# Front phase: folding the query latent's short second feature chunk into one stacked hi/lo matmul operand, with the semaphore counts, fills and DVE order adjusted

A Trainium2 kernel in raw Bass, reviewed for correctness before it was run.

## The reference

~~~python
import jax, jax.numpy as jnp
from jax import lax
import numpy as np
D_MODEL = 1024
BATCH = 1
SEQ = 2048
DEPTH = 1
CHUNK = 64
N_MEM = 256
ROPE_THETA = 10000.0
EPS = 1e-6
NEG = -1e30
SWA_HEADS = 8
SWA_KV_HEADS = 2
SWA_GROUP = SWA_HEADS // SWA_KV_HEADS
SWA_HEAD_DIM = 64
SWA_WINDOW = 128
SWA_WIN_CHUNKS = SWA_WINDOW // CHUNK
MLA_HEADS = 4
MLA_Q_RANK = 192
MLA_KV_RANK = 128
MLA_NOPE_DIM = 64
MLA_ROPE_DIM = 32
MLA_QK_DIM = MLA_NOPE_DIM + MLA_ROPE_DIM
MLA_V_DIM = 64
MLA_QBLOCK = 128
MEM_HEADS = 4
MEM_HEAD_DIM = 64
COL_SWA_Q = SWA_HEADS * SWA_HEAD_DIM
COL_SWA_K = SWA_KV_HEADS * SWA_HEAD_DIM
COL_SWA_V = SWA_KV_HEADS * SWA_HEAD_DIM
COL_MLA_Q = MLA_Q_RANK
COL_MLA_KV = MLA_KV_RANK
COL_MLA_KR = MLA_ROPE_DIM
COL_MEM_Q = MEM_HEADS * MEM_HEAD_DIM
COL_SIZES = (COL_SWA_Q, COL_SWA_K, COL_SWA_V, COL_MLA_Q, COL_MLA_KV, COL_MLA_KR, COL_MEM_Q)
D_IN = sum(COL_SIZES)
SPLIT_POINTS = tuple(int(v) for v in np.cumsum(COL_SIZES)[:-1])
MIX_WIDTH = SWA_HEADS * SWA_HEAD_DIM + MLA_HEADS * MLA_V_DIM + MEM_HEADS * MEM_HEAD_DIM
D_FF = 4 * D_MODEL
kernel_name = "hybrid_swa_mla_memxattn_block"
def rms_norm(x, g):
    xf = x.astype(jnp.float32)
    y = xf * lax.rsqrt(jnp.mean(xf * xf, axis=-1, keepdims=True) + EPS)
    return (y * g.astype(jnp.float32)).astype(x.dtype)
def rope_tables(seq, dim):
    inv = 1.0 / (ROPE_THETA ** (jnp.arange(0, dim, 2, dtype=jnp.float32) / dim))
    ang = jnp.arange(seq, dtype=jnp.float32)[:, None] * inv[None, :]
    return jnp.cos(ang), jnp.sin(ang)
def apply_rope(x, cos, sin):
    d2 = x.shape[-1] // 2
    x1, x2 = x[..., :d2], x[..., d2:]
    c = cos[None, :, None, :]
    s = sin[None, :, None, :]
    return jnp.concatenate([x1 * c - x2 * s, x2 * c + x1 * s], axis=-1).astype(x.dtype)
def swa_sink_attention(q, k, v, sinks):
    B, S = q.shape[0], q.shape[1]
    nC = S // CHUNK
    W = SWA_WIN_CHUNKS
    qc = q.reshape(B, nC, CHUNK, SWA_KV_HEADS, SWA_GROUP, SWA_HEAD_DIM)
    pad = ((0, 0), ((W - 1) * CHUNK, 0), (0, 0), (0, 0))
    kp = jnp.pad(k, pad).reshape(B, nC + W - 1, CHUNK, SWA_KV_HEADS, SWA_HEAD_DIM)
    vp = jnp.pad(v, pad).reshape(B, nC + W - 1, CHUNK, SWA_KV_HEADS, SWA_HEAD_DIM)
    kb = jnp.concatenate([kp[:, j:j + nC] for j in range(W)], axis=2)
    vb = jnp.concatenate([vp[:, j:j + nC] for j in range(W)], axis=2)
    s = jnp.einsum('bnqhgd,bnkhd->bnhgqk', qc, kb).astype(jnp.float32) * (SWA_HEAD_DIM ** -0.5)
    key_chunk = jnp.arange(nC)[:, None] - (W - 1) + jnp.arange(W * CHUNK)[None, :] // CHUNK
    valid = (key_chunk >= 0)[None, :, None, None, None, :]
    s = jnp.where(valid, s, NEG)
    sink = sinks.astype(jnp.float32).reshape(SWA_KV_HEADS, SWA_GROUP)[None, None, :, :, None, None]
    m = jnp.maximum(jnp.max(s, axis=-1, keepdims=True), sink)
    p = jnp.exp(s - m)
    denom = jnp.sum(p, axis=-1, keepdims=True) + jnp.exp(sink - m)
    o = jnp.einsum('bnhgqk,bnkhd->bnqhgd', (p / denom).astype(v.dtype), vb)
    return o.reshape(B, S, SWA_HEADS * SWA_HEAD_DIM)
def mla_attention(q, k, v):
    B, S = q.shape[0], q.shape[1]
    nQB = S // MLA_QBLOCK
    scale = MLA_QK_DIM ** -0.5
    key_chunk = jnp.arange(S) // CHUNK
    q_blocks = q.reshape(B, nQB, MLA_QBLOCK, MLA_HEADS, MLA_QK_DIM).transpose(1, 0, 2, 3, 4)
    q_chunks = (jnp.arange(S) // CHUNK).reshape(nQB, MLA_QBLOCK)
    def block(args):
        qb, qch = args
        s = jnp.einsum('bqhd,bkhd->bhqk', qb, k).astype(jnp.float32) * scale
        mask = key_chunk[None, :] <= qch[:, None]
        s = jnp.where(mask[None, None], s, NEG)
        p = jax.nn.softmax(s, axis=-1)
        return jnp.einsum('bhqk,bkhd->bqhd', p.astype(v.dtype), v)
    o = lax.map(block, (q_blocks, q_chunks))
    return o.transpose(1, 0, 2, 3, 4).reshape(B, S, MLA_HEADS * MLA_V_DIM)
def memory_attention(q, k, v):
    B, S = q.shape[0], q.shape[1]
    s = jnp.einsum('bqhd,bkhd->bhqk', q, k).astype(jnp.float32) * (MEM_HEAD_DIM ** -0.5)
    p = jax.nn.softmax(s, axis=-1)
    o = jnp.einsum('bhqk,bkhd->bqhd', p.astype(v.dtype), v)
    return o.reshape(B, S, MEM_HEADS * MEM_HEAD_DIM)
def setup_inputs(seed: int = 0) -> dict:
    key = jax.random.key(seed)
    ks = jax.random.split(key, 24)
    f32 = jnp.float32
    def w(k, shape, fan_in):
        return jax.random.normal(k, shape, f32) * (fan_in ** -0.5)
    def gain(k, shape):
        return 1.0 + 0.02 * jax.random.normal(k, shape, f32)
    L = DEPTH
    return {
        "x": jax.random.normal(ks[0], (BATCH, SEQ, D_MODEL), f32),
        "mem": jax.random.normal(ks[1], (BATCH, N_MEM, D_MODEL), f32),
        "g_attn": gain(ks[2], (L, D_MODEL)),
        "w_in": w(ks[3], (L, D_MODEL, D_IN), D_MODEL),
        "swa_q_norm": gain(ks[4], (L, SWA_HEAD_DIM)),
        "swa_k_norm": gain(ks[5], (L, SWA_HEAD_DIM)),
        "swa_sinks": 0.5 * jax.random.normal(ks[6], (L, SWA_HEADS), f32),
        "mla_q_a_norm": gain(ks[7], (L, MLA_Q_RANK)),
        "mla_w_uq": w(ks[8], (L, MLA_Q_RANK, MLA_HEADS * MLA_QK_DIM), MLA_Q_RANK),
        "mla_kv_a_norm": gain(ks[9], (L, MLA_KV_RANK)),
        "mla_w_ukv": w(ks[10], (L, MLA_KV_RANK, MLA_HEADS * (MLA_NOPE_DIM + MLA_V_DIM)), MLA_KV_RANK),
        "mla_q_norm": gain(ks[11], (L, MLA_QK_DIM)),
        "mla_k_norm": gain(ks[12], (L, MLA_QK_DIM)),
        "mem_norm": gain(ks[13], (L, D_MODEL)),
        "mem_w_kv": w(ks[14], (L, D_MODEL, 2 * MEM_HEADS * MEM_HEAD_DIM), D_MODEL),
        "mem_q_norm": gain(ks[15], (L, MEM_HEAD_DIM)),
        "mem_k_norm": gain(ks[16], (L, MEM_HEAD_DIM)),
        "w_o": w(ks[17], (L, MIX_WIDTH, D_MODEL), MIX_WIDTH),
        "g_ffn": gain(ks[18], (L, D_MODEL)),
        "w_ff1": w(ks[19], (L, D_MODEL, D_FF), D_MODEL),
        "w_ff2": w(ks[20], (L, D_FF, D_MODEL), D_FF),
    }
def reference(x, mem, g_attn, w_in, swa_q_norm, swa_k_norm, swa_sinks, mla_q_a_norm, mla_w_uq,
              mla_kv_a_norm, mla_w_ukv, mla_q_norm, mla_k_norm, mem_norm, mem_w_kv, mem_q_norm,
              mem_k_norm, w_o, g_ffn, w_ff1, w_ff2):
    B, S, _ = x.shape
    cos_a, sin_a = rope_tables(S, SWA_HEAD_DIM)
    cos_r, sin_r = rope_tables(S, MLA_ROPE_DIM)
    for l in range(DEPTH):
        h = rms_norm(x, g_attn[l])
        proj = h @ w_in[l]
        sq, sk, sv, mq_a, mkv_a, mk_r, memq = jnp.split(proj, SPLIT_POINTS, axis=-1)
        qa = rms_norm(sq.reshape(B, S, SWA_HEADS, SWA_HEAD_DIM), swa_q_norm[l])
        ka = rms_norm(sk.reshape(B, S, SWA_KV_HEADS, SWA_HEAD_DIM), swa_k_norm[l])
        va = sv.reshape(B, S, SWA_KV_HEADS, SWA_HEAD_DIM)
        qa = apply_rope(qa, cos_a, sin_a)
        ka = apply_rope(ka, cos_a, sin_a)
        out_a = swa_sink_attention(qa, ka, va, swa_sinks[l])
        qb = (rms_norm(mq_a, mla_q_a_norm[l]) @ mla_w_uq[l]).reshape(B, S, MLA_HEADS, MLA_QK_DIM)
        kv = (rms_norm(mkv_a, mla_kv_a_norm[l]) @ mla_w_ukv[l]).reshape(
            B, S, MLA_HEADS, MLA_NOPE_DIM + MLA_V_DIM)
        k_nope, vb = kv[..., :MLA_NOPE_DIM], kv[..., MLA_NOPE_DIM:]
        k_rope = jnp.broadcast_to(mk_r[:, :, None, :], (B, S, MLA_HEADS, MLA_ROPE_DIM))
        kb = jnp.concatenate([k_nope, k_rope], axis=-1)
        qb = rms_norm(qb, mla_q_norm[l])
        kb = rms_norm(kb, mla_k_norm[l])
        qb = jnp.concatenate([qb[..., :MLA_NOPE_DIM],
                              apply_rope(qb[..., MLA_NOPE_DIM:], cos_r, sin_r)], axis=-1)
        kb = jnp.concatenate([kb[..., :MLA_NOPE_DIM],
                              apply_rope(kb[..., MLA_NOPE_DIM:], cos_r, sin_r)], axis=-1)
        out_b = mla_attention(qb, kb, vb)
        mkv = rms_norm(mem, mem_norm[l]) @ mem_w_kv[l]
        km, vm = jnp.split(mkv, 2, axis=-1)
        km = rms_norm(km.reshape(B, N_MEM, MEM_HEADS, MEM_HEAD_DIM), mem_k_norm[l])
        vm = vm.reshape(B, N_MEM, MEM_HEADS, MEM_HEAD_DIM)
        qm = rms_norm(memq.reshape(B, S, MEM_HEADS, MEM_HEAD_DIM), mem_q_norm[l])
        out_m = memory_attention(qm, km, vm)
        mixed = jnp.concatenate([out_a, out_b, out_m], axis=-1)
        x = x + mixed @ w_o[l]
        hf = rms_norm(x, g_ffn[l])
        x = x + jnp.square(jax.nn.relu(hf @ w_ff1[l])) @ w_ff2[l]
    return x
_drawn_inputs = setup_inputs
def setup_inputs(seed=0):
    import zlib
    import numpy as np
    out = dict(_drawn_inputs(seed))
    spreads = {}
    factors = {'g_attn': 8.0,
     'swa_q_norm': 8.0,
     'swa_k_norm': 8.0,
     'swa_sinks': 8.0,
     'mla_q_a_norm': 8.0,
     'mla_kv_a_norm': 8.0,
     'mla_q_norm': 8.0,
     'mla_k_norm': 8.0,
     'mem_norm': 8.0,
     'mem_q_norm': 8.0,
     'mem_k_norm': 8.0,
     'g_ffn': 9.482}
    for name, (base, spread) in spreads.items():
        noise = np.random.default_rng([zlib.crc32(name.encode()), seed]).standard_normal(out[name].shape)
        drawn = base * np.exp(spread * noise) if base else spread * noise
        out[name] = __import__('jax').numpy.asarray(drawn.astype(out[name].dtype))
    for name, factor in factors.items():
        out[name] = (out[name] * factor).astype(out[name].dtype)
    return out
~~~

## The kernel before

This version passed the check below.

Parts that the change does not touch are left out, as marked.

~~~python
from contextlib import ExitStack
import numpy as np
import concourse.bass as bass
from concourse import mybir
ALU = mybir.AluOpType
ACT = mybir.ActivationFunctionType
AX = mybir.AxisListType
F32 = mybir.dt.float32
F32R = mybir.dt.float32r
P = 128
SEQ, DM, FF = 2048, 1024, 4096
NMEM = 256
KD = DM // P
NT = SEQ // P
CHUNK = 64
EPS = 1e-6
THETA = 10000.0
SH, SKV, SD = 8, 2, 64
SG = SH // SKV
LH, LQR, LKR, LN, LR, LV = 4, 192, 128, 64, 32, 64
LD = LN + LR
MH, MD = 4, 64
C_K = SH * SD
C_V = C_K + SKV * SD
C_QA = C_V + SKV * SD
C_KVA = C_QA + LQR
C_KR = C_KVA + LKR
C_MQ = C_KR + LR
DIN = C_MQ + MH * MD
CUTS = [(0, C_K), (C_K, C_KVA), (C_KVA, DIN)]
HP = SH // 2
MP = MH // 2
LC = LH * LD // P
VW = 66
ROPE_W = 2 * SD
ROPE_L = 2 * LR
# ... lines 37 to 53 left out
ALONE = {}
# ... lines 55 to 91 left out
UQ = 512
QT = UQ // P
CW = 512
RQ, RL = 5, 3
KP, KR, VR = 3, 3, 4
def rings(nc, ctx, base):
    R = dict(at=base)
# ... lines 99 to 107 left out
    for name, n in (("kp", KP), ("k", KR), ("v", VR), ("q", RQ), ("ql", RL)):
        R[name + "_loaded"] = [ctx.enter_context(nc.semaphore(f"a_{name}_loaded{b}")) for b in range(n)]
    R["front_m_stored"], R["front_lv_stored"] = (ctx.enter_context(nc.semaphore(f"p_{n}_stored")) for n in ("m", "lv"))
    for n in ("l", "mo"):
        R[f"front_{n}_stored"] = [ctx.enter_context(nc.semaphore(f"p_{n}_stored{b}")) for b in range(2)]
    R["q_filled"], R["k_filled"] = (ctx.enter_context(nc.semaphore(f"a_{x}_filled")) for x in "qk")
# ... lines 114 to 138 left out
NE = 4
def early_visits(nc, ctx, A, S, R, x_at):
# ... lines 141 to 143 left out
    def sem(name):
        sems.append(nc.alloc_semaphore(f"e_{name}"))
        return sems[-1]
    KB, HC = 1024, DM // 2
# ... lines 148 to 158 left out
    x_loaded, stored = [sem(f"x_loaded{v}") for v in range(NE)], ctx.enter_context(nc.semaphore("e_stored"))
# ... lines 160 to 229 left out
def opening(nc, c, sb, sem, ident, A, S, W, x, x_loaded, at, xT_hi1, xT_lo1, banks):
    NMT = NMEM // P
    KVW = 2 * MH * MD
    def over(name, shape, offset, dt=F32):
        return nc.alloc_sbuf_tensor_at("m_" + name, shape, dt, offset=offset)
    KB = 1024
# ... lines 236 to 398 left out
                scalar_keys=scalar_keys, vector=vector, vector_weights=vector_weights, vector_keys=vector_keys, tensor=tensor,
                tensor_products=tensor_products, tensor_keys=tensor_keys, weights_ready=weights_ready,
                stores_done=stores_done, keys_read=keys_read)
def front(nc, ctx, ident, A, S, W, R, X, E):
    SCALE = float(SD) ** -0.5
    KEYS = 2 * CHUNK
    NB8 = 2 * HP
    B_PE, R_PE, C_PE, D_PE = 3, 3, 2, 2
    N_ACT, N_POOL, N_DVE = 6, 3, 12
    H_ACT, H_DVE = 7, 5
    L_ACT, L_POOL, L_DVE = 4, 3, 10
    W_DVE, V_POOL = 6, 4
    sems = list(E["sems"])
    with ExitStack() as c:
        def sb(name, shape, dt=F32):
            return c.enter_context(nc.sbuf_tensor("p_" + name, shape, dt))
        def ps(name, shape):
            return c.enter_context(nc.psum_tensor("p_" + name, shape, F32))
        def sem(name):
            sems.append(nc.alloc_semaphore("p_" + name))
# ... lines 419 to 433 left out
        lat = sb("lat", [P, 3, P])
        lq = sb("lq", [P, LH, LD])
        lkv = sb("lkv", [P, LH, LN + LV])
        sq_lq = sb("sq_lq", [P, LH, LD])
        at["lh"] = nc.sbuf_base
        lh = sb("lh", [P, 2, LH, LD])
        lturn = sb("lturn", [P, 2 * LH, LR])
        at["mo"] = nc.sbuf_base
        mo = [sb(f"mo{b}", [P, HP, P]) for b in range(2)]
        m_hi, m_lo = sb("m_hi", [P, MP, P], F32R), sb("m_lo", [P, MP, P], F32R)
        sb("m_room", [P, 2 * MP, P])
        q_st = sb("q_st", [P, 2, SH, CHUNK], F32R)
        q_pair = [[q_st[x * SD:(x + 1) * SD, :, e::2, :].rearrange("d n k q -> d k n q") for e in range(2)] for x in range(2)]
        lat_hi = sb("lat_hi", [P, 3, P], F32R)
        lat_lo = sb("lat_lo", [P, 3, P], F32R)
        sq_lk = sb("sq_lk", [P, LH, LN])
        at["l_hi"] = nc.sbuf_base
        l_hi = [sb(f"l_hi{j}", [P, LC, P], F32R) for j in range(2)]
        l_lo = [sb(f"l_lo{j}", [P, LC, P], F32R) for j in range(2)]
        sb("l_room", [P, 4, P])
        p_hi = sb("p_hi", [P, 2, SH * CHUNK], F32R)
        p_lo = sb("p_lo", [P, 2, SH * CHUNK], F32R)
        lv = sb("lv", [P, LH, 2, VW], F32R)
        k_hi = [sb(f"k_hi{b}", [P, SKV, 3, CHUNK], F32R) for b in range(2)]
        k_lo = [sb(f"k_lo{b}", [P, SKV, 3, CHUNK], F32R) for b in range(2)]
# ... lines 459 to 462 left out
        g_qk = sb("g_qk", [P, SH + SKV, SD])
        g_lat = sb("g_lat", [P, 2, LD])
        g_up = sb("g_up", [P, 3])
        uq_hi = sb("uq_hi", [P, 2, LH * LD], F32R)
        uq_lo = sb("uq_lo", [P, 2, LH * LD], F32R)
        ukv_hi = sb("ukv_hi", [P, LH * (LN + LV)], F32R)
        ukv_lo = sb("ukv_lo", [P, LH * (LN + LV)], F32R)
        consts = sb("consts", [P, 32])
        stat_x = [sb(f"stat_x{b}", [P, 4]) for b in range(2)]
        stat = sb("stat", [P, 16])
        kr_sum = sb("kr_sum", [P, 2])
        kr = sb("kr", [P, 2, LR])
        stat_l = sb("stat_l", [P, 2, LH])
        sink_raw = sb("sink_raw", [P, SH])
        sink = sb("sink", [P, NB8])
        tops = sb("tops", [P, NB8])
        sums = sb("sums", [P, NB8])
        prob = sb("prob", [P, NB8, KEYS + 2])
        last_hi, last_lo = ([nc.alloc_sbuf_tensor_at(f"p_last_{x}{j}", [P, LC, P], F32R, offset=at["proj"] + (2 * j + e) * 2048)
                             for j in range(2)] for e, x in enumerate(("hi", "lo")))
        pP = [ps(f"pP{j}", [P, 512]) for j in range(2)]
        pG = ps("pG", [P, 1024])
        pB = ps("pB", [P, 512])
        pC = ps("pC", [P, 512])
        pD = ps("pD", [P, 1024])
        q_turned = [pG[e * SD:(e + 1) * SD, 0:HP * P].rearrange("d (k n q) -> d k n q", k=HP, n=2) for e in range(2)]
        turned_view = [p[:, :].rearrange("p (k q) -> p k q", q=P) for p in (pG, pD)]
        key_view = [pD[0:MD, b * 512:(b + 1) * 512].rearrange("d (h q) -> d h q", q=P) for b in range(2)]
        y_bank = [p[:, :] for p in pP]
        O = opening(nc, c, sb, sem, ident, A, S, W, x, X["loaded"], at, xT_hi[1], xT_lo[1],
                    (turned_view, (pB[:, :], pC[:, :]), key_view))
        gains_loaded, sink_loaded, sink_made = sem("gains_loaded"), sem("sink_loaded"), sem("sink_made")
        x_loaded = X["loaded"]
        tab_s_loaded = [sem(f"tab_s_loaded{b}") for b in range(2)]
        tab_l_loaded = [sem(f"tab_l_loaded{b}") for b in range(2)]
        up_loaded, g_up_loaded = sem("up_loaded"), sem("g_up_loaded")
        up_hi, up_lo = sem("up_hi"), sem("up_lo")
        const_made, first_tops = sem("const_made"), sem("first_tops")
        x_squared, x_rms = sem("x_squared"), sem("x_rms")
        x_turned, x_hi_done, x_lo_done = sem("x_turned"), sem("x_hi_done"), sem("x_lo_done")
        projected = sem("projected")
        n_act, n_pool, n_dve = sem("n_act"), sem("n_pool"), sem("n_dve")
        lat_made = sem("lat_made")
        kr_kept, v_split = sem("kr_kept"), sem("v_split")
        r_turned, m_turned = sem("r_turned"), sem("m_turned")
        h_act, h_dve = sem("h_act"), sem("h_dve")
# ... lines 509 to 521 left out
                if s == 0 and prepare:
                    prepare()
            for s in range(6, NT):
                body(0, s)
            drain(*(tile_at(0, n) for n in range(NT - 3, NT)))
        def first(t):
            return not t.reg and t.n == 0
        def next_of(t):
            return t.n + 1 if t.reg else min(t.n + 1, NT - 1)
        FILLS = 15
        UP = ((P, LH * LD), (LQR - P, LH * LD), (LKR, LH * (LN + LV)))
        up_raw = [x[:, :, :].rearrange("p h d -> p (h d)") for x in (lq, sq_lq, lkv)]
        up_his = (uq_hi[:, 0, :], uq_hi[:, 1, :], ukv_hi[:, :])
        up_los = (uq_lo[:, 0, :], uq_lo[:, 1, :], ukv_lo[:, :])
        with nc.Block() as block:
            @block.sync
            def _(sp):
                def span(t):
                    return bass.ds(t.n * P, P)
# ... lines 541 to 550 left out
                O["sync"](sp)
                for k, (r, w) in enumerate(UP):
                    src = A["mla_w_uq"][0, k * P:k * P + r, :] if k < 2 else A["mla_w_ukv"][0]
                    sp.dma_start(up_raw[k][0:r, :], src).then_inc(up_loaded, 16)
                with nc.allow_non_contiguous_dma(reason="one gain per feature"):
                    for k, (r, w) in enumerate(UP):
                        gain = A["mla_q_a_norm"][0, k * P:k * P + r] if k < 2 else A["mla_kv_a_norm"][0]
                        sp.dma_start(g_up[0:r, k:k + 1], gain.rearrange("(p a) -> p a", a=1)).then_inc(g_up_loaded, 16)
                for dst, src in ((g_lat[:, 0, :], A["mla_q_norm"][0:1, :].broadcast_to([P, LD])),
                                 (g_lat[:, 1, :], A["mla_k_norm"][0:1, :].broadcast_to([P, LD]))):
                    sp.dma_start(dst, src).then_inc(gains_loaded, 16)
                for gain, to in (("swa_q_norm", slice(0, SH)), ("swa_k_norm", slice(SH, SH + SKV))):
# ... lines 563 to 576 left out
                def store_m(t):
# ... lines 578 to 580 left out
                    sp.dma_start(S["q_mem"][1].rearrange("e d k t -> (e d) k t")[:, :, span(t)], m_lo[:, :, :].bitcast(F32)).then_inc(m_stored, 16)
                def store_l(t, hi, lo):
                    for j, dst in enumerate((S["q_mla"], S["k_mla"])):
                        wait(sp, l_hi_done, t.n * 2 + 1 + j)
                        sp.dma_start(dst[0].rearrange("c p t -> p c t")[:, :, span(t)], hi[j][:, :, :].bitcast(F32)).then_inc(l_stored[j], 16)
                        wait(sp, l_lo_done, t.n * 2 + 1 + j)
                        sp.dma_start(dst[1].rearrange("c p t -> p c t")[:, :, span(t)], lo[j][:, :, :].bitcast(F32)).then_inc(l_stored[j], 16)
                def drain(ta, tb, tc):
                    load_tab_l(tc)
# ... lines 590 to 648 left out
            def _(pool):
                O["gpsimd"](pool)
                pool.memset(consts[:, 0:14], 1.0 / SD).then_inc(const_made, 1)
                wait(pool, const_made, 1)
                pool.memset(consts[:, 14:15], 1.0 / LQR).then_inc(const_made, 1)
                wait(pool, const_made, 2)
                pool.memset(consts[:, 15:16], 1.0 / LKR).then_inc(const_made, 1)
                wait(pool, const_made, 3)
                pool.memset(consts[:, 16:32], -0.5).then_inc(const_made, 1)
                wait(pool, const_made, 4)
                pool.memset(lat[:, 1, LQR - P:], 0.0).then_inc(const_made, 1)
                wait(pool, const_made, 5)
                pool.memset(k_hi[0][:, :, 2, :].bitcast(F32), 0.0).then_inc(const_made, 1)
# ... lines 662 to 665 left out
                wait(pool, const_made, 8)
                pool.memset(prob[:, :, KEYS:], 0.0).then_inc(const_made, 1)
                for e in range(2):
                    wait(pool, const_made, 9 + e)
                    pool.memset(lv[:, :, e, LV:].bitcast(F32), 1.0 - e).then_inc(const_made, 1)
                pool.wait_ge(const_made, 11)
                pool.memset(k_lo[0][SD:, :, :, :].bitcast(F32), 0.0).then_inc(const_made, 1)
                pool.wait_ge(const_made, 12)
                pool.memset(k_lo[1][SD:, :, :, :].bitcast(F32), 0.0).then_inc(const_made, 1)
                for e, rest in enumerate((uq_hi, uq_lo)):
                    pool.wait_ge(const_made, 13 + e)
                    pool.memset(rest[LQR - P:, 1, :].bitcast(F32), 0.0).then_inc(const_made, 1)
                wait(pool, const_made, FILLS)
                def prepare():
                    wait(pool, gains_loaded, 16 * 4)
                def head_roots(t, st):
                    wait(pool, n_dve, t.n * N_DVE + 6)
                    st.link(pool.tensor_scalar(stat[:, :], stat[:, :], EPS, 1.0, ALU.add, ALU.mult))
                    st.link(pool.tensor_tensor(stat[:, :], stat[:, :], consts[:, 16:32], ALU.pow))
                def head_gains(t, st):
                    wait(pool, n_dve, t.n * N_DVE + 7)
                    st.link(pool.tensor_tensor(nrm[:, :, :], nrm[:, :, :], g_qk[:, :, :], ALU.mult))
                    st.end()
                def split_values(t):
# ... lines 690 to 692 left out
                    wait(pool, weighed, t.n - 1)
                    own, mix, before = v_own[t.b], v_mix[t.b], v_own[1 - t.b]
                    st.link(pool.tensor_scalar(own[:, 0, :], proj[:, C_V:C_QA], 1.0, 1.0, ALU.mult, ALU.mult))
                    st.link(pool.tensor_tensor(own[:, 1, :], proj[:, C_V:C_QA], own[:, 0, :].bitcast(F32), ALU.subtract))
# ... lines 697 to 699 left out
                    else:
                        st.link(pool.tensor_scalar(mix[CHUNK:, :, :], before[CHUNK:, :, :].bitcast(F32), 1.0, 1.0, ALU.mult, ALU.mult))
                    st.end()
                def scale_probs(t):
# ... lines 704 to 709 left out
                def latent_roots(t, st):
                    wait(pool, l_dve, t.n * L_DVE + 3)
                    flat = stat_l[:, :, :].rearrange("p a h -> p (a h)")
                    st.link(pool.tensor_scalar(flat, flat, 1.0 / LD, EPS, ALU.mult, ALU.add))
                    st.link(pool.tensor_tensor(flat, flat, consts[:, 16:16 + 2 * LH], ALU.pow))
                def latent_gains(t, st):
                    wait(pool, l_dve, t.n * L_DVE + 6)
# ... lines 717 to 770 left out
            def _(ac):
                ac.preload_act_table(ACT.Exp)
                O["scalar"](ac)
                def prepare():
                    O["scalar_keys"](ac)
                    wait(ac, sink_loaded, 16)
                    for n in range(2):
                        for e in range(2):
                            half = slice(e * CHUNK, (e + 1) * CHUNK)
                            ac.activation(sink[half, n * HP:(n + 1) * HP], sink_raw[half, :].rearrange("p (k e) -> p k e", e=2)[:, :, e],
                                          ACT.Copy, scale=1.0 / SCALE).then_inc(sink_made, 1)
                    wait(ac, up_loaded, 16 * 3)
                    wait(ac, g_up_loaded, 16 * 3)
                    for k, (r, w) in enumerate(UP):
                        ac.activation(up_his[k][0:r, :], up_raw[k][0:r, :], ACT.Copy, scale=g_up[0:r, k:k + 1]).then_inc(up_hi, 1)
                def keep(st, t, j):
                    a, z = CUTS[j]
                    src, by = pP[(t.b + j) % 2][:, 0:z - a], stat_x[t.b][:, 2:3]
                    wait(ac, projected, t.n * B_PE + j + 1)
                    st.add(ac.activation(proj[:, a:z], src, ACT.Copy, scale=by))
                    st.add(ac.activation(sq[:, a:z], src, ACT.Square, scale=by))
                def lat_high(t, st, src, turn):
                    wait(ac, r_turned, t.n * R_PE + turn)
                    wait(ac, up_made, t.n * C_PE)
                    st.add(ac.activation(lat_hi[:, :, :], src[:, 0:3 * P].rearrange("p (a q) -> p a q", q=P), ACT.Copy))
                def query_highs(t, st, turn):
                    for e in range(2):
# ... lines 798 to 802 left out
                def keys_taken(t, st):
                    wait(ac, r_turned, t.n * R_PE + 3)
                    src = pB[0:SD, 0:SKV * P].rearrange("d (g n q) -> d g n q", g=SKV, n=2)
                    st.add(ac.activation(k_hi[t.b][0:SD, :, 0:2, :], src, ACT.Copy))
                    st.add(ac.activation(k_hi[1 - t.b][0:SD, :, 2, :], src[:, :, 1, :], ACT.Copy))
# ... lines 808 to 819 left out
                def scale_latents(t, turn):
                    st = Chain(ac, lat_made, t.n, 2)
                    wait(ac, n_pool, t.n * N_POOL + 2)
                    wait(ac, r_turned, (t.n - 1) * R_PE + turn)
                    st.add(ac.activation(lat[:, 0:2, :].rearrange("p a q -> p (a q)")[:, 0:LQR], proj[:, C_QA:C_KVA], ACT.Copy,
                                         scale=stat[:, 14:15]))
                    st.add(ac.activation(lat[:, 2, :], proj[:, C_KVA:C_KR], ACT.Copy, scale=stat[:, 15:16]))
# ... lines 827 to 840 left out
                def take_values(t):
                    wait(ac, lv_stored, 16 * t.n)
                    ac.activation(lv[:, :, 0, 0:LV], pC[:, :].rearrange("p (h d) -> p h d", h=LH)[:, :, LN:], ACT.Copy).then_inc(lv_hi_done, 1)
                def square_keys(t, st):
                    st.add(ac.activation(sq_lk[:, :, :], pC[:, :].rearrange("p (h d) -> p h d", h=LH)[:, :, 0:LN], ACT.Square))
# ... lines 846 to 908 left out
                def body(i, s):
# ... lines 910 to 968 left out
                    if s == NT - 1:
                        t = tile_at(i, s - 1)
                        st = Chain(ac, h_act, t.n, H_ACT)
                        query_highs(t, st, 1)
                        lat_high(t, st, pC, 2)
                        key_highs(t, st)
                    if live(t0, NT):
# ... lines 976 to 981 left out
            def _(dve):
                O["vector"](dve)
                def prepare():
                    O["vector_keys"](dve)
                    wait(dve, const_made, FILLS)
                    wait(dve, g_up_loaded, 16 * 3)
                    for k, (r, w) in enumerate(UP):
                        wait(dve, up_hi, k + 1)
                        dve.scalar_tensor_tensor(out=up_los[k][0:r, :], in0=up_raw[k][0:r, :], scalar=g_up[0:r, k:k + 1],
                                                 in1=up_his[k][0:r, :].bitcast(F32), op0=ALU.mult, op1=ALU.subtract).then_inc(up_lo, 1)
                    wait(dve, gains_loaded, 16 * 4)
                    wait(dve, sink_made, 4)
                def head_sums(t, n):
                    wait(dve, n_act, (t.n + 1) * N_ACT)
                    wait(dve, lat_made, 2 * t.n)
                    n.add(dve.tensor_reduce(stat[:, 0:10], sq[:, 0:C_V].rearrange("p (h d) -> p h d", d=SD), AX.X, ALU.add))
                    n.add(dve.tensor_reduce(stat[:, 10:14], sq[:, C_MQ:].rearrange("p (h d) -> p h d", d=MD), AX.X, ALU.add))
                    n.add(dve.tensor_reduce(stat[:, 14:15], sq[:, C_QA:C_KVA], AX.X, ALU.add))
                    n.add(dve.tensor_reduce(stat[:, 15:16], sq[:, C_KVA:C_KR], AX.X, ALU.add))
                    n.link(dve.tensor_reduce(kr_sum[:, t.b:t.b + 1], sq[:, C_KR:C_MQ], AX.X, ALU.add))
                    n.link(dve.tensor_tensor(stat[:, :], stat[:, :], consts[:, 0:16], ALU.mult))
                def lat_low(t, st, src, after):
                    wait(dve, h_act, t.n * H_ACT + after)
                    st.add(dve.tensor_tensor(lat_lo[:, :, :], src[:, 0:3 * P].rearrange("p (a q) -> p a q", q=P),
                                             lat_hi[:, :, :].bitcast(F32), ALU.subtract))
                def query_low(t, st, after, e):
                    wait(dve, h_act, t.n * H_ACT + after)
                    st.add(dve.tensor_tensor(q_pair[1][e], q_turned[e], q_pair[0][e].bitcast(F32), ALU.subtract))
                def query_lows(t, st, after):
                    for e in range(2):
                        query_low(t, st, after + e, e)
                def key_lows(t, st, after):
                    wait(dve, h_act, t.n * H_ACT + after)
                    src = pB[0:SD, 0:SKV * P].rearrange("d (g n q) -> d g n q", g=SKV, n=2)
                    st.add(dve.tensor_tensor(k_lo[t.b][0:SD, :, 0:2, :], src, k_hi[t.b][0:SD, :, 0:2, :].bitcast(F32), ALU.subtract))
                    st.add(dve.tensor_tensor(k_lo[1 - t.b][0:SD, :, 2, :], src[:, :, 1, :], k_hi[1 - t.b][0:SD, :, 2, :].bitcast(F32), ALU.subtract))
# ... lines 1018 to 1040 left out
                def below_max(t, w):
# ... lines 1042 to 1044 left out
                    w.add(dve.tensor_tensor(prob[:, :, KEYS], sink[:, :], tops[:, :], ALU.subtract))
                def rotate_latents(t):
                    l = Chain(dve, l_dve, t.n, L_DVE)
                    l.k = 6
# ... lines 1049 to 1068 left out
                def prob_sums(t, w):
                    wait(dve, exp_done, t.n + 1)
                    if first(t):
                        dve.memset(prob[:, 0:HP, CHUNK:KEYS], 0.0).then_inc(const_made, 1)
                        wait(dve, const_made, FILLS + 1)
                    wait(dve, scaled, t.n)
                    w.link(dve.tensor_reduce(sums[:, :], prob[:, :, 0:KEYS + 1], AX.X, ALU.add))
                    w.link(dve.reciprocal(sums[:, :], sums[:, :]))
                    w.end()
                def latent_sums(t, l):
# ... lines 1079 to 1081 left out
                    l.link(dve.tensor_tensor(stat_l[:, 1, :], stat_l[:, 1, :], kr_sum[:, t.b:t.b + 1].broadcast_to([P, LH]), ALU.add))
                def latent_low(t, j, src, hi, lo):
                    wait(dve, l_hi_done, t.n * 2 + 1 + j)
                    dve.tensor_tensor(lo[j][:, :, :], src[:, 0:LC * P].rearrange("p (c q) -> p c q", q=P),
                                      hi[j][:, :, :].bitcast(F32), ALU.subtract).then_inc(l_lo_done, 1)
                def mem_low(t, src):
                    wait(dve, m_hi_done, t.n + 1)
# ... lines 1089 to 1098 left out
                def drain(ta, tb, tc):
# ... lines 1100 to 1132 left out
                    row_max(tc, w)
                    rotate_latents(tb)
                    below_max(tc, w)
                    l = Chain(dve, l_dve, tc.n, L_DVE)
                    latent_sums(tc, l)
                    prob_sums(tc, w)
                    E["add"](dve, y_bank[0], 2, 0)
                    latent_low(tb, 0, pC, l_hi, l_lo)
                    E["add"](dve, y_bank[1], 2, 1)
                    latent_low(tb, 1, pD, l_hi, l_lo)
                    norm_latents(tc, l)
                    E["add"](dve, y_bank[0], 3, 0)
                    rotate_latents(tc)
                    prob_low(tc)
                    E["add"](dve, y_bank[1], 3, 1)
                    for j, src in enumerate((pC, pG)):
                        latent_low(tc, j, src, last_hi, last_lo)
                def body(i, s):
# ... lines 1151 to 1157 left out
                    if live(t, NT):
                        st = Chain(dve, h_dve, t.n, H_DVE)
                        lat_low(t, st, pC, 1)
                        query_lows(t, st, 2)
                        key_lows(t, st, 5)
                        st.end()
                    tr = tile_at(i, s - 3)
                    if live(tr, NT):
                        prob_low(tr)
                    if live(tn, NT):
                        norm_heads(tn, n)
                    tw = tile_at(i, s - 2)
                    w = Chain(dve, w_dve, tw.n, W_DVE)
                    if live(tr, NT):
                        rotate_latents(tr)
                    if live(tw, NT):
                        row_max(tw, w)
                        below_max(tw, w)
                    if live(tn, NT):
                        rotate_heads(tn, n)
                    if live(tw, NT):
                        prob_sums(tw, w)
                        l = Chain(dve, l_dve, tw.n, L_DVE)
                        latent_sums(tw, l)
                    t = tile_at(i, s + 1)
                    if live(t, NT):
                        wait(dve, x_hi_done, t.n + 1)
                        dve.tensor_tensor(xT_lo[t.b][:, :, :], pG[:, :].rearrange("p (k q) -> p k q", q=P),
                                          xT_hi[t.b][:, :, :].bitcast(F32), ALU.subtract).then_inc(x_lo_done, 1)
                    if live(tr, NT):
                        latent_low(tr, 0, pC, l_hi, l_lo)
                    if live(tn, NT):
                        mem_low(tn, pB[:, 0:MP * P])
                    if live(tr, NT):
                        latent_low(tr, 1, pD, l_hi, l_lo)
                    if s == NT - 1:
                        st = Chain(dve, h_dve, tn.n, H_DVE)
                        query_lows(tn, st, 1)
                        lat_low(tn, st, pC, 3)
                        key_lows(tn, st, 5)
                        st.end()
# ... lines 1199 to 1202 left out
            def _(pe):
# ... lines 1204 to 1209 left out
                        if ready:
                            ready(pe, k)
                        if inside and k == KD - 1:
                            inside()
                        ins = products(pe, pP[(t.b + j) % 2][:, 0:z - a],
                                       [(xT_hi[t.b][:, k, :], xT_lo[t.b][:, k, :], W["in_hi"][:, k, a:z], W["in_lo"][:, k, a:z])],
                                       first=k == 0, last=k == KD - 1)
                    ins.then_inc(projected, 1)
                def up(t, j):
                    k, e = j // 3, j % 3
                    hi, lo = (uq_hi[:, k, :], uq_lo[:, k, :]) if k < 2 else (ukv_hi[:, :], ukv_lo[:, :])
                    if first(t) and j == 0:
                        wait(pe, up_lo, 3)
                    ins = pe.matmul(pC[:, :] if k == 2 else pB[:, 0:LH * LD], (lat_hi, lat_hi, lat_lo)[e][:, k, :], (hi, lo, hi)[e],
                                    start=j in (0, 6), stop=j in (5, 8))
                    if j in (5, 8):
                        ins.then_inc(up_made, 1)
                def score(t, before=None):
                    wait(pe, h_dve, (t.n + 1) * H_DVE)
                    wait(pe, h_act, (t.n + 1) * H_ACT)
                    for b in range(NB8):
                        n, hp = b // HP, b % HP
                        g = hp * 2 // SG
                        pick = slice(0, 3, 2) if n == 0 else slice(0, 2)
                        out = pG[:, b * KEYS:(b + 1) * KEYS].rearrange("p (a k) -> p a k", a=2)
                        q = q_st[:, n, 2 * hp:2 * hp + 2, :].rearrange("d h q -> d (h q)")
                        mixes = before is not None and b >= ALONE_FIRST
                        if mixes and b == ALONE_FIRST:
                            weights_made(before)
                        pe.matmul(out, q, k_hi[t.b][:, g, pick, :], start=True, stop=False)
                        if mixes:
                            weigh_part(before, 2 * (b - ALONE_FIRST))
                        ins = pe.matmul(out, q, k_lo[t.b][:, g, pick, :], start=False, stop=True)
                        if b == NB8 - 1:
                            ins.then_inc(scored, 1)
                        if mixes:
                            weigh_part(before, 2 * (b - ALONE_FIRST) + 1)
                        else:
                            up(t, b)
                    for j in range(NB8 if before is None else ALONE_FIRST, 9):
                        up(t, j)
                ALONE_FIRST = 2
                def weights_made(t):
                    wait(pe, p_lo_done, t.n + 1)
                    wait(pe, v_split, (t.n + 1) * V_POOL)
                def weigh_part(t, m):
                    n, g, j = m // 6, m // 3 % 2, m % 3
                    v, e, p = (v_mix if n == 0 else v_own)[t.b], (0, 0, 1)[j], (p_hi, p_lo, p_hi)[j]
                    cols, feat = slice(g * SG * CHUNK, (g + 1) * SG * CHUNK), slice(g * SD, (g + 1) * SD)
# ... lines 1259 to 1286 left out
                def turn_keys(t):
                    for h in range(SKV):
                        ins = pe.transpose(pB[0:SD, h * P:(h + 1) * P], nrm[:, SH + h, :], ident[:, :])
                    ins.then_inc(r_turned, 1)
                def turn_probs(t):
# ... lines 1292 to 1393 left out
ROWS_BLK = 512
HD = DM // 2
HF = FF // 2
KH = KD // 2
UNITS = HF // P
NOPS = 7
# ... lines 1400 to 1411 left out
def mlp(nc, ctx, F, A, S, out, bank):
    N1 = 2 * UNITS
    KT = HF // P
    AR, WRG = 6, 6
# ... lines 1416 to 1418 left out
    def sem(name):
        return ctx.enter_context(nc.semaphore(f"f_{name}"))
    KB = 1024
    HI, LO, SLOT, SUMS, TMP = (124 * KB, 140 * KB, 116 * KB), (132 * KB, 148 * KB, 156 * KB), 80 * KB, (108 * KB, 172 * KB), 164 * KB
    KEEP = [[178, 180, 182, 184, 202, 204, 114], [188, 190, 192, 194, 196, 198, 200]]
# ... lines 1424 to 1480 left out
    def is_unit(u, n):
        return isinstance(u.n, int) and u.n == n
    def left(u, j):
        raw, sums = w1_raw[u.par], w1_sum[u.par]
        return {P1: raw[:, 0, 0:KH, :], P2: raw[:, 0, KH:, :], P4: raw[:, 1, KH:, :], P7: raw[:, 1, 0:KH, :],
                P5: sums[:, 0, :, :], P6: sums[:, 1, :, :], P3: sums[:, 2, :, :]}[j]
    STEPS = NOPS * KT
    Q1, Q2, Q6, Q7, Q4, Q5, Q3 = range(NOPS)
    RIGHT_SUMS_AT = [AR + 1 + 2 * n for n in range(KT)]
    STREAM = {Q1: (0, 0), Q2: (1, 0), Q6: (0, 0), Q3: (1, 1)}
# ... lines 1491 to 1509 left out
    ENDS = {Q2: (0, 0), Q4: (1, 0), Q5: (1, 1), Q3: (0, 1)}
# ... lines 1511 to 1533 left out
    def split_w1_hi(ac, u, j):
# ... lines 1535 to 1537 left out
        wait(ac, made[j], u.n)
        ac.activation(w1_hi[j][:, :, :], left(u, j), ACT.Copy).then_inc(w_hi_done, 1)
    def split_w1_lo(dve, u, j):
        wait(dve, w_hi_done, split_count(u, j))
        dve.tensor_tensor(w1_lo[j][:, :, :], left(u, j), w1_hi[j][:, :, :].bitcast(F32), ALU.subtract).then_inc(w_lo_done, 1)
    def keep_p1(ac, u):
        wait(ac, made[P1], u.n + 1)
# ... lines 1545 to 1552 left out
    T = dict(load_t=load_t, sum_w1=sum_w1, split_w1_hi=split_w1_hi, split_w1_lo=split_w1_lo, keep_p1=keep_p1, product=product)
# ... lines 1554 to 1906 left out
def attend_and_project(nc, ctx, ident, F, A, S, R, E, banks, M):
    NU = SEQ // UQ
    VD = 64
    LAG, GAP = 4, 4
    LOWEST = -3.0e38
    R32, RP, RS = 4, 5, 2
    HC = DM // 2
    RX, RW = 4, 3
    TB = 32
# ... lines 1916 to 1922 left out
    for u in range(NU):
        for hd in heads:
            n = QT * (u + 1) if hd["causal"] else NMEM // P
            U = len(units)
# ... lines 1927 to 1938 left out
    N, NUNITS = len(steps), len(units)
# ... lines 1940 to 1954 left out
    for n in reversed(range(len(chunks))):
        U = chunks[n][0]
# ... lines 1957 to 1959 left out
    for n in range(len(chunks)):
        U = chunks[n][0]
# ... lines 1962 to 1990 left out
    RAMP = -6
    visits, portion_slot = [], []
    LOCAL_OF = (range(NE, 8), range(8, 11), range(11, 13), range(13, NT), ())
# ... lines 1994 to 2013 left out
    NV = len(visits)
    visit_of = {x: v for v, x in enumerate(visits)}
    LOCAL = [v for v, x in enumerate(visits) if x[1] == 0]
# ... lines 2017 to 2021 left out
    EARLY = (NV - QT, NV - QT + 1, NV - QT + 2)
# ... lines 2023 to 2082 left out
    KB = 1024
# ... lines 2084 to 2089 left out
    def sem(name):
        return ctx.enter_context(nc.semaphore(f"a_{name}"))
# ... lines 2092 to 2149 left out
    LAST = NUNITS // 4 - 1
# ... lines 2151 to 2157 left out
    def sync(sp):
# ... lines 2159 to 2166 left out
        for s in slots:
# ... lines 2168 to 2202 left out
            for v in of("x_load", s):
# ... lines 2204 to 2206 left out
                if part:
                    if t >= NE:
                        before = visit_of[t, 0]
                        sp.wait_ge(x2_stored[before % RX], 16 * (before // RX + 1))
                    sp.dma_start(x2[v % RX][:, :], S["x_local"][t * P:(t + 1) * P, :]).then_inc(x_loaded[v % RX], 16)
                else:
# ... lines 2213 to 2579 left out
def hybrid_block(nc, x, mem, g_attn, w_in, swa_q_norm, swa_k_norm, swa_sinks, mla_q_a_norm, mla_w_uq,
                 mla_kv_a_norm, mla_w_ukv, mla_q_norm, mla_k_norm, mem_norm, mem_w_kv, mem_q_norm,
                 mem_k_norm, w_o, g_ffn, w_ff1, w_ff2, rope, out):
    A = dict(x=x, mem=mem, g_attn=g_attn, w_in=w_in, swa_q_norm=swa_q_norm, swa_k_norm=swa_k_norm,
# ... lines 2584 to 2587 left out
    def dram(name, shape, dt=F32):
        return nc.dram_tensor(f"s_{name}", shape, dt, kind="Internal").ap()
    S = dict(
# ... lines 2591 to 2597 left out
    with ExitStack() as ctx:
        alone = ctx.enter_context(nc.semaphore("alone"))
        for e in (nc.gpsimd, nc.sync, nc.tensor):
            ALONE[e.engine] = alone
        ident = ctx.enter_context(nc.sbuf_tensor("ident", [P, P], F32))
        R = rings(nc, ctx, nc.sbuf_base)
        with ExitStack() as c:
            W = dict(in_hi=c.enter_context(nc.sbuf_tensor("w_in_hi", [P, KD, DIN], F32R)), lo_at=nc.sbuf_base,
                     in_lo=c.enter_context(nc.sbuf_tensor("w_in_lo", [P, KD, DIN], F32R)))
            E = early_visits(nc, ctx, A, S, R, nc.sbuf_base)
            X = dict(x=[c.enter_context(nc.sbuf_tensor(f"p_x{b}", [P, DM], F32)) for b in range(2)],
                     loaded=[ctx.enter_context(nc.semaphore(f"p_x_loaded{b}")) for b in range(2)])
            front(nc, ctx, ident, A, S, W, R, X, E)
        with ExitStack() as c:
            base = nc.sbuf_base
            F = dict(base=base,
                     w1_raw=[nc.alloc_sbuf_tensor_at(f"w1_raw{b}", [P, 2, KD, P], F32, offset=base + 65536 + 8192 * b) for b in range(2)],
                     w1_loaded=[ctx.enter_context(nc.semaphore(f"w1_loaded{b}")) for b in range(2)],
                     w1_view=A["w_ff1"][0].rearrange("(k p) f -> p k f", p=P))
            TOP = [base + 16384 * j for j in range(4)]
# ... lines 2618 to 2620 left out
            F["t_loaded"] = [ctx.enter_context(nc.semaphore(f"f_t_loaded{j}")) for j in range(NOPS)]
            F["t_hi_done"], F["t_lo_done"] = (ctx.enter_context(nc.semaphore(f"f_t_{x}_done")) for x in ("hi", "lo"))
            banks = [c.enter_context(nc.psum_tensor(f"bank{b}", [P, 512], F32)) for b in range(8)]
            M = mlp(nc, ctx, F, A, S, out, banks)
            T = attend_and_project(nc, ctx, ident, F, A, S, R, E, banks, M)
# ... lines 2626 to 2648 left out
INPUTS = ["x", "mem", "g_attn", "w_in", "swa_q_norm", "swa_k_norm", "swa_sinks", "mla_q_a_norm", "mla_w_uq",
          "mla_kv_a_norm", "mla_w_ukv", "mla_q_norm", "mla_k_norm", "mem_norm", "mem_w_kv", "mem_q_norm",
          "mem_k_norm", "w_o", "g_ffn", "w_ff1", "w_ff2"]
def kernel(**inputs):
# ... lines 2653 to 2656 left out
    for name, a in [(n, inputs[n]) for n in INPUTS] + [("rope", rope_table())]:
        a = np.ascontiguousarray(a)
        arrays[f"in_{name}"] = a
        args.append(nc.dram_tensor(f"in_{name}", a.shape, mybir.dt.from_np(a.dtype), kind="ExternalInput").ap())
    out = nc.dram_tensor("out", (1, SEQ, DM), F32, kind="ExternalOutput").ap()
# ... lines 2662 to 2665 left out
~~~

## The change

The second chunk of the MLA query latent fills only 64 of 128 partitions, so the unused upper half of `lat_hi[:, 1, :]` now carries that chunk's low part, and the upper half of `uq_hi[:, 1, :]` carries a second copy of the weights. One matmul then yields both hi·hi and lo·hi, which cuts the up-projection from nine matmuls per tile to eight and lets `lat_lo` drop its middle chunk. `uq_lo` keeps zeros in its upper half, so the hi·lo product gains nothing unwanted. On the vector engine, `rotate_latents` is moved behind the score maxima so that the exponentials can start sooner.

~~~diff
--- before.py
+++ after.py
@@ -404,9 +404,9 @@
     KEYS = 2 * CHUNK
     NB8 = 2 * HP
     B_PE, R_PE, C_PE, D_PE = 3, 3, 2, 2
     N_ACT, N_POOL, N_DVE = 6, 3, 12
-    H_ACT, H_DVE = 7, 5
+    H_ACT, H_DVE = 7, 6
     L_ACT, L_POOL, L_DVE = 4, 3, 10
     W_DVE, V_POOL = 6, 4
     sems = list(E["sems"])
     with ExitStack() as c:
@@ -444,9 +444,9 @@
         sb("m_room", [P, 2 * MP, P])
         q_st = sb("q_st", [P, 2, SH, CHUNK], F32R)
         q_pair = [[q_st[x * SD:(x + 1) * SD, :, e::2, :].rearrange("d n k q -> d k n q") for e in range(2)] for x in range(2)]
         lat_hi = sb("lat_hi", [P, 3, P], F32R)
-        lat_lo = sb("lat_lo", [P, 3, P], F32R)
+        lat_lo = sb("lat_lo", [P, 2, P], F32R)
         sq_lk = sb("sq_lk", [P, LH, LN])
         at["l_hi"] = nc.sbuf_base
         l_hi = [sb(f"l_hi{j}", [P, LC, P], F32R) for j in range(2)]
         l_lo = [sb(f"l_lo{j}", [P, LC, P], F32R) for j in range(2)]
@@ -495,9 +495,9 @@
         x_loaded = X["loaded"]
         tab_s_loaded = [sem(f"tab_s_loaded{b}") for b in range(2)]
         tab_l_loaded = [sem(f"tab_l_loaded{b}") for b in range(2)]
         up_loaded, g_up_loaded = sem("up_loaded"), sem("g_up_loaded")
-        up_hi, up_lo = sem("up_hi"), sem("up_lo")
+        up_hi, up_lo, up_doubled = sem("up_hi"), sem("up_lo"), sem("up_doubled")
         const_made, first_tops = sem("const_made"), sem("first_tops")
         x_squared, x_rms = sem("x_squared"), sem("x_rms")
         x_turned, x_hi_done, x_lo_done = sem("x_turned"), sem("x_hi_done"), sem("x_lo_done")
         projected = sem("projected")
@@ -527,9 +527,9 @@
         def first(t):
             return not t.reg and t.n == 0
         def next_of(t):
             return t.n + 1 if t.reg else min(t.n + 1, NT - 1)
-        FILLS = 15
+        FILLS = 14
         UP = ((P, LH * LD), (LQR - P, LH * LD), (LKR, LH * (LN + LV)))
         up_raw = [x[:, :, :].rearrange("p h d -> p (h d)") for x in (lq, sq_lq, lkv)]
         up_his = (uq_hi[:, 0, :], uq_hi[:, 1, :], ukv_hi[:, :])
         up_los = (uq_lo[:, 0, :], uq_lo[:, 1, :], ukv_lo[:, :])
@@ -671,11 +671,10 @@
                 pool.wait_ge(const_made, 11)
                 pool.memset(k_lo[0][SD:, :, :, :].bitcast(F32), 0.0).then_inc(const_made, 1)
                 pool.wait_ge(const_made, 12)
                 pool.memset(k_lo[1][SD:, :, :, :].bitcast(F32), 0.0).then_inc(const_made, 1)
-                for e, rest in enumerate((uq_hi, uq_lo)):
-                    pool.wait_ge(const_made, 13 + e)
-                    pool.memset(rest[LQR - P:, 1, :].bitcast(F32), 0.0).then_inc(const_made, 1)
+                pool.wait_ge(const_made, 13)
+                pool.memset(uq_lo[LQR - P:, 1, :].bitcast(F32), 0.0).then_inc(const_made, 1)
                 wait(pool, const_made, FILLS)
                 def prepare():
                     wait(pool, gains_loaded, 16 * 4)
                 def head_roots(t, st):
@@ -782,8 +781,10 @@
                     wait(ac, up_loaded, 16 * 3)
                     wait(ac, g_up_loaded, 16 * 3)
                     for k, (r, w) in enumerate(UP):
                         ac.activation(up_his[k][0:r, :], up_raw[k][0:r, :], ACT.Copy, scale=g_up[0:r, k:k + 1]).then_inc(up_hi, 1)
+                    wait(ac, up_hi, 2)
+                    ac.activation(uq_hi[LQR - P:, 1, :], uq_hi[0:LQR - P, 1, :].bitcast(F32), ACT.Copy).then_inc(up_doubled, 1)
                 def keep(st, t, j):
                     a, z = CUTS[j]
                     src, by = pP[(t.b + j) % 2][:, 0:z - a], stat_x[t.b][:, 2:3]
                     wait(ac, projected, t.n * B_PE + j + 1)
@@ -1001,10 +1002,12 @@
                     n.link(dve.tensor_reduce(kr_sum[:, t.b:t.b + 1], sq[:, C_KR:C_MQ], AX.X, ALU.add))
                     n.link(dve.tensor_tensor(stat[:, :], stat[:, :], consts[:, 0:16], ALU.mult))
                 def lat_low(t, st, src, after):
                     wait(dve, h_act, t.n * H_ACT + after)
-                    st.add(dve.tensor_tensor(lat_lo[:, :, :], src[:, 0:3 * P].rearrange("p (a q) -> p a q", q=P),
-                                             lat_hi[:, :, :].bitcast(F32), ALU.subtract))
+                    rest = LQR - P
+                    st.add(dve.tensor_tensor(lat_lo[:, :, :], src[:, 0:3 * P].rearrange("p (a q) -> p a q", q=P)[:, 0::2, :],
+                                             lat_hi[:, 0::2, :].bitcast(F32), ALU.subtract))
+                    st.add(dve.tensor_tensor(lat_hi[rest:, 1, :], src[0:rest, P:2 * P], lat_hi[0:rest, 1, :].bitcast(F32), ALU.subtract))
                 def query_low(t, st, after, e):
                     wait(dve, h_act, t.n * H_ACT + after)
                     st.add(dve.tensor_tensor(q_pair[1][e], q_turned[e], q_pair[0][e].bitcast(F32), ALU.subtract))
                 def query_lows(t, st, after):
@@ -1167,13 +1170,13 @@
                     if live(tn, NT):
                         norm_heads(tn, n)
                     tw = tile_at(i, s - 2)
                     w = Chain(dve, w_dve, tw.n, W_DVE)
-                    if live(tr, NT):
-                        rotate_latents(tr)
                     if live(tw, NT):
                         row_max(tw, w)
                         below_max(tw, w)
+                    if live(tr, NT):
+                        rotate_latents(tr)
                     if live(tn, NT):
                         rotate_heads(tn, n)
                     if live(tw, NT):
                         prob_sums(tw, w)
@@ -1215,16 +1218,18 @@
                                        [(xT_hi[t.b][:, k, :], xT_lo[t.b][:, k, :], W["in_hi"][:, k, a:z], W["in_lo"][:, k, a:z])],
                                        first=k == 0, last=k == KD - 1)
                     ins.then_inc(projected, 1)
                 def up(t, j):
-                    k, e = j // 3, j % 3
-                    hi, lo = (uq_hi[:, k, :], uq_lo[:, k, :]) if k < 2 else (ukv_hi[:, :], ukv_lo[:, :])
                     if first(t) and j == 0:
                         wait(pe, up_lo, 3)
-                    ins = pe.matmul(pC[:, :] if k == 2 else pB[:, 0:LH * LD], (lat_hi, lat_hi, lat_lo)[e][:, k, :], (hi, lo, hi)[e],
-                                    start=j in (0, 6), stop=j in (5, 8))
-                    if j in (5, 8):
+                        wait(pe, up_doubled, 1)
+                    left, right = ((lat_hi[:, 0, :], uq_hi[:, 0, :]), (lat_hi[:, 0, :], uq_lo[:, 0, :]), (lat_lo[:, 0, :], uq_hi[:, 0, :]),
+                                   (lat_hi[:, 1, :], uq_hi[:, 1, :]), (lat_hi[:, 1, :], uq_lo[:, 1, :]),
+                                   (lat_hi[:, 2, :], ukv_hi[:, :]), (lat_hi[:, 2, :], ukv_lo[:, :]), (lat_lo[:, 1, :], ukv_hi[:, :]))[j]
+                    ins = pe.matmul(pB[:, 0:LH * LD] if j < 5 else pC[:, :], left, right, start=j in (0, 5), stop=j in (4, UPS - 1))
+                    if j in (4, UPS - 1):
                         ins.then_inc(up_made, 1)
+                UPS = 8
                 def score(t, before=None):
                     wait(pe, h_dve, (t.n + 1) * H_DVE)
                     wait(pe, h_act, (t.n + 1) * H_ACT)
                     for b in range(NB8):
@@ -1245,9 +1250,9 @@
                         if mixes:
                             weigh_part(before, 2 * (b - ALONE_FIRST) + 1)
                         else:
                             up(t, b)
-                    for j in range(NB8 if before is None else ALONE_FIRST, 9):
+                    for j in range(NB8 if before is None else ALONE_FIRST, UPS):
                         up(t, j)
                 ALONE_FIRST = 2
                 def weights_made(t):
                     wait(pe, p_lo_done, t.n + 1)
~~~

## The check

The check is the build for the chip, then a run in the instruction-level simulator with its race detector on. The run must end, and the outputs must be finite and agree with the reference within bounds. The ways it can end:

A. it passes
B. a data race: two accesses to the same memory (SBUF, PSUM or DRAM) that nothing orders, a PSUM bank conflict among them
C. a semaphore race: a wait that different increments can meet, or an increment or clear that is not ordered with a wait and can change what the wait sees
D. deadlock or hang: instructions wait on each other for ever, whether the build finds the cycle, the simulator stops, or the run times out
E. NaN or inf turns up in an output or on the way
F. wrong values: finite, but they differ from the reference by more than the check allows
G. a read of memory that was never written or still holds another tile's data, or an access out of bounds
H. the build refuses the kernel: no space, an operand or instruction that the hardware rules do not allow, or a check of the builder such as low-precision accumulation
I. the chip stops the program with an error

## The review, before the run

**Algebra.** Rows 64–127 of `lat_hi[:, 1, :]` become the low part. Times the doubled `uq_hi` they give lo·hi, and times the zeroed `uq_lo` they give nothing. The result is hi·hi + hi·lo + lo·hi, as before.

**`lat_hi` ordering.**
- ACT writes the whole tile in `lat_high`. DVE waits `h_act, t.n * H_ACT + after`, then overwrites the upper half.
- PE waits `h_dve, (t.n + 1) * H_DVE`.
- The next ACT write waits `up_made, t.n * C_PE`. This covers PE's reads and, through PE, DVE's write. Safe.

**Partition shift.** PSUM and SBUF inputs at partition 0 with output at 64 is what `query_low` already does for e = 0. The two SBUF inputs in different quadrants that the Trainium skill's VectorE page warns of do not occur.

**Counts.**
- `h_dve`: 2 + 2 + 2 = 6, in both the body and the `s == NT - 1` order.
- `const_made`: 13 after `k_lo[1]`, 14 after `uq_lo`, which equals `FILLS`. DVE's extra fill waits `FILLS + 1`.
- `up`: without `before`, j = 0..7 inside the loop and an empty tail. With `before`, 0 and 1, then 2..7.
- Starts are 0 and 5 and stops 4 and 7, so `up_made` still rises by two per tile. pB and pC keep one accumulation group each.
- Left-out code could still wait on a literal offset inside a tile's `h_dve` span; the visible waits scale with `H_DVE`.

**`uq_hi` upper half.** ACT waits `up_hi, 2` before the copy, and PE waits `up_doubled, 1`. The old Pool memset is gone, so nothing else writes there.

**Moved `rotate_latents`.** `row_max(tw)` needs `scored`, which needs `prob_low(tr)`, and that is still earlier on DVE. The drain already runs `row_max(tc)` before `rotate_latents(tb)`. `rotate_latents` still precedes `prob_sums`, so no exp wait can close a cycle. `l_dve` order by tile is unchanged.

**Least trusted: the SBUF layout behind `lat_lo`.** Shrinking it from `[P, 3, P]` to `[P, 2, P]` moves every later tensor down 512 bytes, including `at["l_hi"] = nc.sbuf_base`. `opening` receives `at` and places its own tensors over these addresses through `alloc_sbuf_tensor_at`. The change does not touch `opening`.

Bytes per partition from `at["mo"]`, before:
- `mo` 4096, `m_hi` + `m_lo` 2048, `m_room` 2048
- `q_st` 4096, `lat_hi` 1536, `lat_lo` 1536, `sq_lk` 1024
- Sum: 16384, exactly 16 KiB

From `at["l_hi"]`:
- `l_hi` 3072, `l_lo` 3072, `l_room` 2048
- `p_hi` 4096, `p_lo` 4096
- Sum: another exact 16 KiB

The memory weights with `KVW = 512` and eight chunks need 8 × 512 × 4 = 16384 bytes for the hi part and the same for lo. `m_room` and `l_room` are never named in the visible code and look like padding that holds these spans.

After the change `at["l_hi"]` is only 15872 bytes past `at["mo"]`. A 16 KiB tensor at `mo` would share 512 bytes with one at `l_hi`: columns 384–511 of its chunk 7 against columns 0–127 of the other's chunk 0.

The ACT split of hi chunk 7 has no evident reason to wait for DVE's or PE's use of lo chunk 0, so the race detector would report an unordered pair. If staging happened to order them, a later read of the shared bytes would find the other tensor's data instead. If `opening` instead uses `at["mo"] + 16 * KB`, the tail runs 512 bytes into `lv`, where Pool fills the ones column.

The doubt is that `opening`'s body is not shown. Overlays of only 8 KiB at each anchor would leave the shift harmless. No room was added to replace the missing 512 bytes, although both earlier gaps have one.

**Other.** One more semaphore is unlikely to exceed what the kernel can allocate. SBUF use shrinks.

Chances: A 0.33, B 0.41, C 0.02, D 0.04, E 0.01, F 0.14, G 0.03, H 0.02, I 0.00

Forecast: B

## The result

The version failed with a data race.

~~~text
RaceCondition: Single-core race (core 0)
WRITE(m_w_hi_79) without proper synchronization with prior op READ(m_w_lo_80) which is PE instruction #26, but this WRITE is only synchronized with PE instructions through #16.
Prior Instruction I-3773 :  PE Matmult out=[dt.float32@p_pB_set:[[512, 128], [1, 512]]] in=[dt.float32r@m_w_lo_80_set:[[4096, 128], [1, 512]], dt.float32r@p_xT_hi1_set:[[1024, 128], [1, 128]]] start_tensor_calc=False stop_tensor_calc=False tile_size=(128, 128) tile_position=(0, 0) 
Current Instruction I-1220 : ACT Activation wait:S[p_mem_w_loaded1]>=16 out=[dt.float32r@m_w_hi_79_set+3584:[[4096, 128], [1, 512]]] in=[dt.float32@m_w_raw_77_set+3584:[[4096, 128], [1, 512]], 0, dt.float32@p_g_mem_set+7:[[8, 128], [1, 1]], 0] func=ActivationFunctionType.Copy  update:S[p_mem_w_hi_done]++1
~~~

## The repair

A later version passed the same check. Against the failing version:

~~~diff
--- before.py
+++ after.py
@@ -439,19 +439,19 @@
         lh = sb("lh", [P, 2, LH, LD])
         lturn = sb("lturn", [P, 2 * LH, LR])
         at["mo"] = nc.sbuf_base
         mo = [sb(f"mo{b}", [P, HP, P]) for b in range(2)]
         m_hi, m_lo = sb("m_hi", [P, MP, P], F32R), sb("m_lo", [P, MP, P], F32R)
         sb("m_room", [P, 2 * MP, P])
         q_st = sb("q_st", [P, 2, SH, CHUNK], F32R)
         q_pair = [[q_st[x * SD:(x + 1) * SD, :, e::2, :].rearrange("d n k q -> d k n q") for e in range(2)] for x in range(2)]
         lat_hi = sb("lat_hi", [P, 3, P], F32R)
-        lat_lo = sb("lat_lo", [P, 2, P], F32R)
+        lat_lo = sb("lat_lo", [P, 3, P], F32R)
         sq_lk = sb("sq_lk", [P, LH, LN])
         at["l_hi"] = nc.sbuf_base
         l_hi = [sb(f"l_hi{j}", [P, LC, P], F32R) for j in range(2)]
         l_lo = [sb(f"l_lo{j}", [P, LC, P], F32R) for j in range(2)]
         sb("l_room", [P, 4, P])
         p_hi = sb("p_hi", [P, 2, SH * CHUNK], F32R)
         p_lo = sb("p_lo", [P, 2, SH * CHUNK], F32R)
         lv = sb("lv", [P, LH, 2, VW], F32R)
         k_hi = [sb(f"k_hi{b}", [P, SKV, 3, CHUNK], F32R) for b in range(2)]
@@ -998,19 +998,19 @@
                     n.add(dve.tensor_reduce(stat[:, 0:10], sq[:, 0:C_V].rearrange("p (h d) -> p h d", d=SD), AX.X, ALU.add))
                     n.add(dve.tensor_reduce(stat[:, 10:14], sq[:, C_MQ:].rearrange("p (h d) -> p h d", d=MD), AX.X, ALU.add))
                     n.add(dve.tensor_reduce(stat[:, 14:15], sq[:, C_QA:C_KVA], AX.X, ALU.add))
                     n.add(dve.tensor_reduce(stat[:, 15:16], sq[:, C_KVA:C_KR], AX.X, ALU.add))
                     n.link(dve.tensor_reduce(kr_sum[:, t.b:t.b + 1], sq[:, C_KR:C_MQ], AX.X, ALU.add))
                     n.link(dve.tensor_tensor(stat[:, :], stat[:, :], consts[:, 0:16], ALU.mult))
                 def lat_low(t, st, src, after):
                     wait(dve, h_act, t.n * H_ACT + after)
                     rest = LQR - P
-                    st.add(dve.tensor_tensor(lat_lo[:, :, :], src[:, 0:3 * P].rearrange("p (a q) -> p a q", q=P)[:, 0::2, :],
+                    st.add(dve.tensor_tensor(lat_lo[:, 0:2, :], src[:, 0:3 * P].rearrange("p (a q) -> p a q", q=P)[:, 0::2, :],
                                              lat_hi[:, 0::2, :].bitcast(F32), ALU.subtract))
                     st.add(dve.tensor_tensor(lat_hi[rest:, 1, :], src[0:rest, P:2 * P], lat_hi[0:rest, 1, :].bitcast(F32), ALU.subtract))
                 def query_low(t, st, after, e):
                     wait(dve, h_act, t.n * H_ACT + after)
                     st.add(dve.tensor_tensor(q_pair[1][e], q_turned[e], q_pair[0][e].bitcast(F32), ALU.subtract))
                 def query_lows(t, st, after):
                     for e in range(2):
                         query_low(t, st, after + e, e)
                 def key_lows(t, st, after):
~~~

## Which parts matter

Each of these was run through the same check:

- only the part of the repair at lines 448 to 448 (from `lat_lo = sb("lat_lo", [P, 2, P], F32R)`) of the failing version: was refused by the build ("AssertionError: tensor_tensor free size mismatch: AP[0] has 384 elements per partition, AP[1] has 256 elements per partition /   line 1204, in _: steps(dve, body, drain, prepare, lambda: O["vector_weights"](dve)) /   line 519, in steps: body(0, s)")
- only the part of the repair at lines 1007 to 1007 (from `st.add(dve.tensor_tensor(lat_lo[:, :, :], src[:, 0:3 * P].rearrange("p`) of the failing version: failed with a data race, as before

## Why

The fault is one line: `lat_lo = sb("lat_lo", [P, 2, P], F32R)`. The algebra no longer needs the middle chunk, but those 512 bytes per partition were also part of a distance on which other tensors rely.

The distance is the one between `at["mo"] = nc.sbuf_base` and `at["l_hi"] = nc.sbuf_base`. Before the change, the tensors allocated between them took, per partition:

- `mo`: 2 × 2048 = 4096 bytes
- `m_hi` and `m_lo`: 2048
- `m_room`: 2048
- `q_st`: 4096
- `lat_hi`: 1536
- `lat_lo`: 1536
- `sq_lk`: 1024

The sum is 16384. With two chunks in `lat_lo` it is 15872.

The message names the tensors that use this space: `m_w_hi_79` and `m_w_lo_80`. The prefix is the one that `over` inside `opening` gives, and `over` places its tensors through `alloc_sbuf_tensor_at` at an offset handed to it. Both have a partition step of 4096 elements, which at 4 bytes is 16384 bytes per partition. That fits eight chunks (`KD`) of `KVW` = 512 columns.

If the hi tensor starts at `at["mo"]` and the lo tensor at `at["l_hi"]`, the last 512 bytes of hi are the first 512 of lo. These are columns 384–511 of hi chunk 7 and columns 0–127 of lo chunk 0.

The two instructions fit this exactly. The ACT instruction writes `m_w_hi_79_set+3584`, and 3584 = 7 × 512, so it makes hi chunk 7. The PE matmul reads `m_w_lo_80_set` from offset 0 for 512 columns, which is lo chunk 0.

The one wait that the message prints on the ACT instruction is `S[p_mem_w_loaded1]>=16`, by its name the load of its raw weights. It is ordered with PE through instruction #16, while the read is #26. With separate storage nothing was needed between these two. With 512 bytes shared, the checker finds a write that nothing orders after the read.

The partial runs decide the repair. Restoring `[P, 3, P]` alone is refused by the build, with 384 elements per partition against 256, because the subtraction still writes `lat_lo[:, :, :]` from a two-chunk source. Slicing `lat_lo[:, 0:2, :]` alone changes nothing on a two-chunk tensor, and the race stays as before.

So the allocation line is the cure, and the slice only makes it legal to build. It is a real cure: the anchors are 16 KiB apart again and the two tensors no longer share bytes. The third chunk is now only padding, since `up` reads `lat_lo[:, 0, :]` and `lat_lo[:, 1, :]`.

The stacked operand, `up_doubled`, `FILLS = 14`, `H_DVE = 6`, the eight-matmul `up` and the moved `rotate_latents` all remain in the version that passed. They have nothing to do with the failure. A separate 512-byte pad tensor between the anchors, as `m_room` and `l_room` appear to be, should serve as well; not run.

The body of `opening` is not printed, so the placement of the two tensors at exactly these anchors is inferred from sizes, chunk numbers and the repair. The evidence also does not settle whether any value came out wrong in the failing run.

## On a chip

It could do harm on a chip: the bytes are truly shared, so hi chunk 7 can replace part of lo chunk 0 before PE has read it, and the memory projection would then be wrong without any error. This rests on the overlap of the two tensors that the message reports and on the Trainium skill's architecture overview, which calls unsynchronised access to the same memory a real hazard. Whether the timing would bring it about is not shown; the message gives the read as the prior one of the pair.

## The review in hindsight

The review chose the right letter and named the cause almost to the byte. The deciding step was to add up the tensors between the two anchors, giving "exactly 16 KiB" before and "only 15872 bytes past `at["mo"]`" after. It then matched that span to a weight tensor of `KVW = 512` and eight chunks.

It went on to name the clash, "columns 384–511 of its chunk 7 against columns 0–127 of the other's chunk 0", and an ACT write with no reason to wait for PE's use of lo chunk 0. The tool's message shows those two chunks, an ACT write and a PE read. The review said openly that the overlays themselves were its doubt.

Its clearances of the semaphore counts, the partition shift and the moved `rotate_latents` are borne out by the repaired version, which keeps all of them and passes.

## What to carry to other kernels

When a tensor shrinks in a kernel that records `nc.sbuf_base` as an anchor and places other tensors there by offset, add up the bytes between neighbouring anchors before and after. A tensor may be serving as spacing even when its data is no longer needed, so where an overlay needs the old distance, put back what was removed as padding. Two overlays that come to overlap can surface as a race between instructions that the change never touched, since they had no reason to wait for each other while their storage was separate.
